# A change to a kernel

A Trainium2 kernel in raw Bass. Each change is traced through the code before it is run; then its result is given, and at the end why.

## The inputs

From the reference program:

~~~python
D_MODEL = 1024
BATCH = 1
SEQ = 512
DEPTH = 1
D_MIX = D_MODEL
HEAD_DIM = 64
N_Q_HEADS = 8
N_KV_HEADS = 2
Q_PER_KV = N_Q_HEADS // N_KV_HEADS
D_ATTN = N_Q_HEADS * HEAD_DIM
D_CONV = D_MIX - D_ATTN
CONV_WIDTH = 31
WINDOW = 128
BLOCK = 128
N_BUCKETS = 32
MAX_EXACT = N_BUCKETS // 2
MAX_DISTANCE = 128
D_FF = int(math.ceil(8 * D_MODEL / 3 / 256) * 256)
EPS = 1e-6
D_Q = N_Q_HEADS * HEAD_DIM
D_KV = N_KV_HEADS * HEAD_DIM
D_IN = D_Q + 2 * D_KV + 2 * D_CONV
A_GROUPS = 4
A_GROUP_DIM = 128
A_WIDTH = A_GROUPS * A_GROUP_DIM
CHUNK = 128
N_HEADS = 4
HEAD_DIM_2 = 128
B_WIDTH = N_HEADS * HEAD_DIM_2
KV_LATENT = 256
ROT_DIM = HEAD_DIM_2 // 4
IDX_HEADS = 4
IDX_DIM = 64
IDX_ROT = IDX_DIM // 4
TOPK_MAX = 256
Q_BLOCK = 128
ROPE_THETA = 500000.0
N_BRANCHES = 2
PEER_HEADS = 8
PEER_KEY_DIM = 256
PEER_HALF = PEER_KEY_DIM // 2
N_KEYS = 128
N_EXPERTS = N_KEYS * N_KEYS
PEER_TOPK = 16
PEER_BLOCK = 128
IN_WIDTH = sum(SPLITS)
_drawn_inputs = setup_inputs
def setup_inputs(seed=0):
    out = dict(first_inputs(seed))
    for name, value in second_inputs(seed + 1).items():
        if name != "x":
            out[name + "_2"] = value
    return out
def setup_inputs(seed=0):
    import zlib
    import numpy as np
    out = dict(_drawn_inputs(seed))
    spreads = {}
    factors = {'conv_ln_b': 3.159,
     'attn_sinks': 7.174,
     'norm1_g_2': 5.615,
     'v_norm_g_2': 25.198,
     'v_norm_b_2': 24.584,
     'spatial_b_2': 2.785,
     'kv_norm_g_2': 8.0,
     'q_norm_g_2': 8.0,
     'k_norm_g_2': 8.0,
     'norm2_g_2': 56.396}
    for name, (base, spread) in spreads.items():
        noise = np.random.default_rng([zlib.crc32(name.encode()), seed]).standard_normal(out[name].shape)
        drawn = base * np.exp(spread * noise) if base else spread * noise
        out[name] = __import__('jax').numpy.asarray(drawn.astype(out[name].dtype))
    for name, factor in factors.items():
        out[name] = (out[name] * factor).astype(out[name].dtype)
    return out
~~~

## The kernel

This version passes the check below. Parts that the changes do not touch are left out, as marked.

~~~python
import math
from contextlib import ExitStack
import numpy as np
import concourse.bass as bass
from concourse import mybir
F32 = mybir.dt.float32
F32R = mybir.dt.float32r
I32 = mybir.dt.int32
U32 = mybir.dt.uint32
ALU = mybir.AluOpType
ACT = mybir.ActivationFunctionType
AX_X = mybir.AxisListType.X
P = 128
T = 512
NT = T // P
D = 1024
# ... lines 17 to 21 left out
NH = 8
WIN = 128
BUCKETS = 32
TAPS = 31
CC = 4
# ... lines 27 to 73 left out
NR, NW = 3, 3
# ... lines 75 to 84 left out
    after = min(slot, GATE_UPS) + max(min(slot, ups) - GATE_UPS, 0)
# ... lines 86 to 106 left out
def block_pair_kernel(nc, A, onehot_rows, inv_freq, out):
    ctx = ExitStack()
    with ctx:
# ... lines 110 to 112 left out
        def s(name):
            if name not in sems:
                sems[name] = ctx.enter_context(nc.semaphore(name))
            return sems[name]
        banks = [ctx.enter_context(nc.psum_tensor(f"bank{b}", [P, 512], F32)) for b in range(8)]
        number = {}
        def bank_of(key):
            return banks[number[key] % 8]
        def wait_full(eng, key):
            n = number[key]
            eng.wait_ge(s(f"full{n % 8}"), n // 8 + 1)
            return banks[n % 8]
        def wait_read(eng, key):
            n = number[key]
            eng.wait_ge(s(f"free{n % 8}"), n // 8 + 1)
        def frees(key):
            return s(f"free{number[key] % 8}")
        units = []
        unit_at = {}
        def unit(key, k, n, parts):
            unit_at[key] = len(units)
# ... lines 134 to 137 left out
        QT = NH * HD // P
        def mixing(name, first, c):
            unit((name, c), KD, P, [(0, win[first + c])])
        gates_at, values_at = QT + 2 + CC, QT + 2
        for c in range(2):
# ... lines 143 to 154 stand in the diff
            rows_unit("wo", A["w_out"], 0, i)
        for c in range(2):
            unit(("pw", c), CC, 2 * P, [(0, A["w_conv_pw"][c])])
        for i in range(2, 4):
# ... lines 159 to 192 left out
        def heads_of(i, per):
            first = (i % 2) * (NH // 2) + (i // 2) * per
            return slice(first, first + per)
# ... lines 196 to 198 left out
        ident = sb("ident", [P, P])
# ... lines 200 to 232 left out
        VROWS = [("mix_pre", KD), ("ffn_pre", KD), ("norm1", KD), ("norm2", KD),
                 ("dw_b", CC), ("ln_g", CC), ("ln_b", CC)]
# ... lines 235 to 241 left out
        with ExitStack() as sc:
            hpad = sb("hpad", [P, CC, TAPS - 1 + T], F32, sc)
            cacc = sb("cacc", [P, CC, T], F32, sc)
            sg = sb("sg", [P, 2, T], F32, sc)
            kk = sb("kk", [P, T], F32, sc)
            vT = sb("vT", [P, T], F32, sc)
            v1 = sb("v1", [P, NT, P], F32, sc)
            q1 = sb("q1", [P, 4, T], F32, sc)
            biasT = sb("biasT", [P, NH, 2 * P], F32, sc)
            sc1 = sb("sc1", [P, 2, NH, 2 * P], F32, sc)
            pT1 = sb("pT1", [P, NH, 2, P], F32, sc)
            sinkb = sb("sinkb", [P, NH], F32, sc)
            st1 = sb("st1", [P, 2, 8, NH], F32, sc)
            relb = sb("relb", [BUCKETS + 1, NH], F32, sc)
# ... lines 256 to 263 stand in the diff
        with ExitStack() as sc:
            fH = sb("fH", [P, KF, T], F32R, sc)
            fL = sb("fL", [P, KF, T], F32R, sc)
        conv_out = fH[:, 9:21, :]
# ... lines 268 to 307 left out
        half_sum, row_sum, half_mean, y_root, y_rec, h_sum, h_root, h_rec = (rst[:, i, :] for i in range(8))
# ... lines 309 to 361 left out
        gain_row = xn[:, :, :].rearrange("p a n -> p (a n)")
        gate_cells = gd.rearrange("x p (t a) -> (x p t) a", a=1)
        u_rows = A["peer_u_rows"]
        v_rows = A["peer_v_2"].rearrange("x p a d -> (x p) (a d)")
# ... lines 366 to 372 stand in the diff
                eng.wait_ge(s("w_beside"), BESIDE_TAPS.index(u) + 1)
            elif u in NORM_LOWS:
                eng.wait_ge(s("w_norm"), NORM_LOWS.index(u) + 1)
            elif u < LOW_BY_DVE:
# ... lines 377 to 381 left out
        def _(pe):
            taken = [0]
            def take(*key):
                n = taken[0]
                taken[0] += 1
                number[key] = n
                if n >= 8:
                    pe.wait_ge(s(f"free{n % 8}"), n // 8)
                return banks[n % 8]
            def full(last, *key):
                last.then_inc(s(f"full{number[key] % 8}"), 1)
            def split(out, wh, wl, xh, xl, first, last, begins=False):
                mm = pe.matmul(out, wh, xh, start=first, stop=False)
# ... lines 395 to 397 left out
                return pe.matmul(out, wl, xh, start=False, stop=last)
            def unit_views(key):
                u = unit_at[key]
# ... lines 401 to 403 left out
            def project(key, out, k0=0, col=0, cols=P, first=True, last=True, x0=0, ready=None, tokens=T, xh=XH, xl=XL,
                        between=None):
                wh, wl = unit_views(key)
                n = units[unit_at[key]][0]
                for k in range(n):
                    if ready:
                        pe.wait_ge(s(ready[0]), ready[1] + k + 1)
                    mm = split(out, wh[:, k, col:col + cols], wl[:, k, col:col + cols], xh[:, x0 + k, 0:tokens],
                               xl[:, x0 + k, 0:tokens],
                               first and k == 0, last and k == n - 1, begins=k == 0 and col == 0)
# ... lines 414 to 416 left out
            def tile(unit_key, key, tokens=T, **kw):
                out = take(*key)
                full(project(unit_key, out[:, 0:tokens], tokens=tokens, **kw), *key)
# ... lines 420 to 438 left out
            def by_halves(n, keys, between=None):
                outs = {}
                def part(i, half):
                    unit_key, key = keys[i]
# ... lines 443 to 462 left out
            def rows_part(name, h, i, outs, xs, last, made, tokens=range(NT), begins=True, ready=None):
                wh, wl = unit_views((name, h, i))
                xh, xl = xs(i)
                for t in tokens:
                    tok = slice(t * P, (t + 1) * P)
                    if i == 0:
                        outs[t] = take(*made, h, t)
                    for j in range(2):
# ... lines 471 to 473 left out
                        mm = split(outs[t][:, :], xh[:, k, tok], xl[:, k, tok], wh[:, j, :], wl[:, j, :], k == 0,
                                   k == 2 * last + 1, begins=begins and j == 0 and t == tokens[0])
                    if i == last:
                        full(mm, *made, h, t)
            def rows_tail(name, outs, xs, last, made):
                for t in range(NT):
                    rows_part(name, 1, last - 1, outs, xs, last, made, (t,), t == 0)
                    rows_part(name, 1, last, outs, xs, last, made, (t,), t == NT - 1)
            def rows_of(name, made, xs, last, first=0, outs=None, ready=None):
                outs = outs or {}
                for i in range(first, last + 1):
                    rows_part(name, 0, i, outs, xs, last, made, ready=ready)
                outs = {}
                for i in range(last - 1):
                    rows_part(name, 1, i, outs, xs, last, made)
                rows_tail(name, outs, xs, last, made)
            def prepare():
                pe.wait_ge(s("ident_made"), 2)
                pe.wait_ge(s("ones_made"), 2)
                for at in range(WARM):
                    pe.transpose(banks[7][:, at % 4 * P:(at % 4 + 1) * P], ident[:, :], ident[:, :])
            def bias_rows():
                pe.wait_ge(s("relb_padded"), 1)
                pe.wait_ge(s("relb_landed"), 32)
                out = take("brow")
                full(pe.matmul(out[0:NH, 0:SKEW], relb[:, :], oneh[:, :], start=True, stop=True), "brow")
            def spread_roots():
                pe.wait_ge(s("diag_made"), NT)
                out = take("spread")
                full(pe.matmul(out[:, :], ones[:, :], rt[:, :], start=True, stop=True), "spread")
            def first_projections():
                bias_rows()
                tile(("cg", 0), ("cg", 0), ready=("x_split", 0))
                tile(("ca", 0), ("ca", 0))
# ... lines 508 to 527 stand in the diff
                per = 512 // w
                for i in range(NH // per):
                    out = take("sc", b, i)
                    for j in range(per):
                        h = heads_of(i, per).start + j
                        half = half_of(h)
                        mm = pe.matmul(out[:, j * w:(j + 1) * w], q1[half, h % 4, b * P:(b + 1) * P],
                                       kk[half, k0:k0 + w], start=True, stop=True)
                    full(mm, "sc", b, i)
            def probs_turned(b):
                kts = [1] if b == 0 else [0, 1]
                pe.wait_ge(s("probs"), b + 1)
                for i in range(NH // 2):
                    out = take("pT", b, i)
                    for j in range(2):
                        for kt in kts:
                            w = (kt if b else 0) * P
                            mm = pe.transpose(out[:, (2 * j + kt) * P:(2 * j + kt + 1) * P],
                                              sc1[:, b % 2, 2 * i + j, w:w + P], ident[:, :])
                    full(mm, "pT", b, i)
# ... lines 548 to 553 stand in the diff
                    half = half_of(h)
                    for kt in kts:
                        mm = pe.matmul(out[half, (h % 4) * P:(h % 4 + 1) * P], v1[:, b - 1 + kt, half],
                                       pT1[:, h, kt, :], start=kt == kts[0], stop=kt == 1)
                full(mm, "o", b)
            def last_chunk_taps(g):
                w0, w1 = TAP_GROUPS[g]
                out = take("cv", g)
                for w in range(w0, w1):
                    pe.wait_ge(s("diags_made"), w + 1)
                    if w == 0:
                        pe.wait_ge(s("gated"), 2 * CC)
                    mm = pe.matmul(out[:, :], tap_diag[w % len(tap_diag)], hpad[:, CC - 1, w:w + T], start=w == w0,
                                   stop=w == w1 - 1)
                full(mm, "cv", g)
# ... lines 569 to 587 stand in the diff
            def conv_tail(mix):
# ... lines 589 to 598 stand in the diff
                    wait_read(pe, ("o", b))
                rows_part("wo", 0, 0, mix, mixed, 3, ("rows", 0), (0, 1))
                square_sum()
                rows_part("wo", 0, 0, mix, mixed, 3, ("rows", 0), (2, 3), False)
                rows_part("wo", 0, 1, mix, mixed, 3, ("rows", 0))
                for c in range(2):
                    for j in range(2):
                        out = take("pw", 2 * c + j)
                        mm = project(("pw", c), out[:, :], col=j * P, x0=4,
                                     ready=("conv_lo", 0) if c == j == 0 else None)
                        full(mm, "pw", 2 * c + j)
            def mix_out(mix):
                rows_of("wo", ("rows", 0), mixed, 3, 2, mix, lambda k: wait_read(pe, ("pw", k - CC)) if k >= CC else None)
# ... lines 612 to 618 left out
            def natural(name, between):
                def part(j, tokens, begins=True):
                    wh, wl = unit_views((name, j))
                    for t in tokens:
# ... lines 623 to 629 left out
                        if j == 3:
                            full(mm, name, t)
                if name == "ci":
                    turned(2, 0)
                    outs = [take(name, t) for t in tiles_of(0)]
# ... lines 635 to 637 left out
                    outs += [take(name, t) for t in tiles_of(1)]
# ... lines 639 to 882 left out
        def _(sp):
            def stream(u):
# ... lines 885 to 887 left out
                for col, src in parts:
                    dst = wraw[:, u % NR, 0:k * n].rearrange("p (k n) -> p k n", k=k)[:, :, col:col + src.shape[2]]
                    sp.dma_start(dst, src).then_inc(s(f"w_landed{u % NR}"), 16)
# ... lines 891 to 898 left out
            sp.dma_start(taps[:, 0:TAPS * CC], A["conv_dw"]).then_inc(s("taps_landed"), 16)
# ... lines 900 to 929 left out
            def load_weighing(x):
# ... lines 931 to 933 left out
                    sp.wait_ge(s(f"a_out{x % NAC}"), 16 * (x // NAC + 1))
                    sp.dma_start(ar[:, x % NAG, :], ad[x]).then_inc(s(f"ag_landed{x % NAG}"), 16)
                if x >= NAG:
                    sp.dma_start(gr[:, x % NAG, :], gd[x]).then_inc(
                        s(f"ag_landed{x % NAG}"), 16)
            for u in range(6, unit_at[("u", 0)]):
                stream(u)
                if u == unit_at[("q", 0)]:
                    bias_spread()
                if u == unit_at[("q", 2)]:
                    bias_back()
# ... lines 945 to 951 stand in the diff
                        sp.wait_ge(s("zeros_made"), 1)
                    half, x = (u - unit_at[("wg", 4)]) // 4 % 2, (u - unit_at[("wg", 4)]) // 8 * 2 * ZBLOCKS
                    sp.dma_start(gd[x:x + 2 * ZBLOCKS, :, half * ZRUN:(half + 1) * ZRUN].rearrange("x p t -> p x t"),
                                 zeros[:, :].unsqueeze(1).to_broadcast([P, 2 * ZBLOCKS, ZRUN])).then_inc(
                                     s("zeroed"), 16)
                if u == unit_at[("wg", 3)]:
# ... lines 958 to 967 left out
            for u in range(unit_at[("u", 0)], unit_at[("u", NEXP - 1)] + 1):
                stream(u)
                if u == unit_at[("wq", 4)]:
                    wait_read(sp, ("xt", 3, 1, KD // 2 - 1))
                    sp.dma_start(gain_row, A["norm2_row"].partition_broadcast(P)).then_inc(s("gain_row_landed"), 16)
                for x in range(NEXP):
                    if unit_at[("u", x)] == u:
# ... lines 975 to 982 left out
            for x in range(NEXP):
                stream(unit_at[("e", x)])
# ... lines 985 to 990 left out
        def _(pool):
            pool.memset(ones[:, :], 1.0).then_inc(s("ones_made"), 1)
            pool.memset(eps[:, :], EPS).then_inc(s("ones_made"), 1)
            pool.memset(ident[:, :], 0.0).then_inc(s("ident_made"), 1)
# ... lines 995 to 1048 left out
        def _(act):
            cast = [0]
            arrived = [0] * NR
            def cast_to(key_or_u, ahead=2):
                u1 = key_or_u if type(key_or_u) is int else unit_at[key_or_u] + ahead
                while cast[0] <= min(u1, len(units) - 1):
                    u = cast[0]
                    k, n, parts = units[u]
                    arrived[u % NR] += 16 * len(parts)
                    act.wait_ge(s(f"w_landed{u % NR}"), arrived[u % NR])
                    if u >= NW:
                        act.wait_ge(s("w_begun"), u - NW + 2)
                    act.activation(WH[:, u % NW, 0:k * n], wraw[:, u % NR, 0:k * n], ACT.Copy).then_inc(s("w_hi"), 1)
                    cast[0] += 1
            def root_mean(m, n=D):
                ss = wait_full(act, ("ss", m))
                act.activation(rt[:, :], ss[:, :], ACT.Sqrt, bias=eps[:, 0:1], scale=1.0 / n).then_inc(frees(("ss", m)), 1)
# ... lines 1066 to 1079 left out
            def row_root(j, t):
                act.wait_ge(s("rows_squared"), 8 * j + 4 + t + 1)
                act.wait_ge(s("half_means"), j + 1)
                act.activation(y_root[:, t:t + 1], row_sum[:, t:t + 1], ACT.Sqrt, bias=half_mean[:, t:t + 1],
                               scale=1.0 / D).then_inc(s("y_roots"), 1)
            def norm_root(n, t):
# ... lines 1086 to 1094 left out
                act.activation(h_root[:, t:t + 1], h_sum[:, t:t + 1], ACT.Sqrt, bias=eps[:, 0:1],
                               scale=1.0 / D).then_inc(s("norm_roots"), 1)
            def high_half(n, half, gain, chunks=range(KD)):
                tok = half_of_tokens(half)
                for c in chunks:
                    src = wait_full(act, ("xt", n, half, c // 2))
                    at = c % 2 * HALF
                    act.activation(XH[:, c, tok], src[:, at:at + HALF], ACT.Copy, scale=vcol(gain, c)).then_inc(
                        s("x_hi"), 1)
            def prepare():
# ... lines 1105 to 1110 left out
                cast_to(0)
                for c in range(KD):
                    act.wait_ge(s(f"xt_landed{c}"), 16)
                    act.activation(XH[:, c, :], y[:, c, :], ACT.Copy, scale=vcol("mix_pre", c)).then_inc(s("xt_hi"), 1)
                cast_to(1)
# ... lines 1116 to 1118 left out
                cast_to(2)
                norm_root(0, 2)
                norm_root(0, 3)
            def spread_roots():
                src = wait_full(act, ("spread",))
                act.activation(rstd[:, :], src[:, :], ACT.Copy).then_inc(frees(("spread",)), 1)
            def bias_rows():
                src = wait_full(act, ("brow",))
                act.activation(brow, src[0:NH, 0:SKEW], ACT.Copy).then_inc(frees(("brow",)), 1)
            def sigmoid(c):
                wait_read(act, ("cg", c))
                act.activation(sg[:, c % 2, :], sg[:, c % 2, :], ACT.Sigmoid).then_inc(s("sigmoids"), 1)
            def first_projections():
                cast_to(("ca", 0))
                cast_to(("cg", 1))
                spread_roots()
                sigmoid(0)
                cast_to(("ca", 1))
# ... lines 1137 to 1156 stand in the diff
                    if w >= len(tap_diag):
                        g = next(n for n, (w0, w1) in enumerate(TAP_GROUPS) if w0 <= w - len(tap_diag) < w1)
                        wait_full(act, ("cv", g))
                    at = w * CC + CC - 1
                    act.activation(tap_diag[w % len(tap_diag)], ident[:, :], ACT.Copy,
                                   scale=taps[:, at:at + 1]).then_inc(s("diags_made"), 1)
                    diags[0] = w + 1
            def attention():
                def exps(b):
                    w = P if b == 0 else 2 * P
                    st = st1[:, b % 2]
                    act.wait_ge(s("sink_gap"), b + 1)
                    for h in range(NH):
                        act.activation(sc1[:, b % 2, h, 0:w], sc1[:, b % 2, h, 0:w], ACT.Exp, bias=st[:, 1, h:h + 1],
                                       accum_out=st[:, 2, h:h + 1])
# ... lines 1172 to 1182 stand in the diff
                        kt0 = 1 if b == 0 else 0
                        if b and i == 0:
                            wait_full(act, ("o", b - 1))
# ... lines 1186 to 1192 stand in the diff
                                   ACT.Copy).then_inc(s("att_hi"), 1)
            def conv_tail():
                cast_to(("wo", 0, 1), 0)
                for c in range(CC):
                    act.wait_ge(s("centred"), c + 1)
                    square(c, cacc[:, c, :])
                root_mean(1, CC * P)
                cast_to(("pw", 0), 0)
                for c in range(CC):
# ... lines 1202 to 1204 left out
                    act.activation(XH[:, 4 + c, :], cacc[:, c, :], ACT.Copy).then_inc(s("conv_hi"), 1)
                cast_to(("pw", 1), 1)
                for c in range(CC):
                    src = wait_full(act, ("pw", c))
                    act.activation(conv_out[:, 4 + c, :], src[:, :], ACT.Copy).then_inc(s("pw_hi"), 1)
            def rows_and_norm(name, j, last, gain):
                n = j + 1
                root_table()
                if j < 2:
                    cast_to((name, 0, last), 1)
                    for t in range(NT):
                        row_square(j, 0, t)
                cast_to((name, 1, last), 1)
# ... lines 1218 to 1223 left out
                cast_to((name, 1, last), 2)
# ... lines 1225 to 1227 left out
                cast_to((name, 1, last), 3)
                if n == 3:
                    for q in range(4):
                        src = wait_full(act, ("sk", q))
                        act.activation(skT[:, 4 * q:4 * q + 4, :].rearrange("p a b -> p (a b)"), src[:, :],
                                       ACT.Copy).then_inc(frees(("sk", q)), 1)
# ... lines 1234 to 1236 left out
            def feed_forward():
                def high(c):
                    wait_read(act, ("fu", c))
                    act.activation(fH[:, c, :], ff[:, c % 2, :], ACT.Copy).then_inc(s("f_hi"), 1)
# ... lines 1241 to 1255 left out
            def root(dst, src, n, signal):
                act.activation(dst, src, ACT.Sqrt, bias=eps[:, 0:1], scale=1.0 / n).then_inc(s(signal), 1)
            def second_projections():
# ... lines 1259 to 1263 left out
                for t in range(NT):
# ... lines 1265 to 1267 left out
                    act.activation(ck[:, t, :], src[:, 0:256], ACT.Copy).then_inc(frees(("ci", t)), 1)
# ... lines 1269 to 1272 left out
                act.activation(kwT[:, :], src[0:68, :], ACT.Copy).then_inc(frees(("kw", 0)), 1)
# ... lines 1274 to 1277 left out
                def index_relu(b):
                    n = (b + 1) * P
                    for h in range(4):
# ... lines 1281 to 1283 left out
                        act.activation(rl[:, h % 2, 0:n], src[:, 0:n], ACT.Relu, scale=HD ** -0.5).then_inc(
# ... lines 1285 to 1289 left out
                act.activation(widx[:, :, :], kw[:, :, 64:68], ACT.Copy, scale=0.5).then_inc(frees(("kwn", 0)), 1)
                u2(1)
                u2(2)
                for h in range(3):
                    src = wait_full(act, ("iT", h))
                    act.activation(qiT[:, h, :], src[:, :], ACT.Copy).then_inc(frees(("iT", h)), 1)
                for j in range(2):
                    src = wait_full(act, ("cT", j))
                    act.activation(cnT[:, j, :], src[:, :], ACT.Copy).then_inc(frees(("cT", j)), 1)
                u2(3)
                index_relu(1)
                for i in range(2):
# ... lines 1302 to 1304 left out
                    act.activation(vv[:, 2 * i:2 * i + 2, :], kv[:, :, 1, :], ACT.Copy).then_inc(frees(("kv", i)), 1)
# ... lines 1306 to 1309 left out
                for t in range(NT):
                    src = wait_full(act, ("qn", t))
                    act.activation(qk[:, t, 0:4, :], src[:, :].rearrange("p (h d) -> p h d", h=4), ACT.Copy).then_inc(
                        frees(("qn", t)), 1)
                src = wait_full(act, ("wT", 0))
                act.activation(wT[:, :, :], src[:, :].rearrange("p (g n) -> p g n", g=GR), ACT.Copy).then_inc(
# ... lines 1316 to 1333 left out
            def sparse_attention():
                def heads():
                    for h in range(5):
                        src = wait_full(act, ("hT", h))
                        act.activation(qkT[:, h, :], src[:, :], ACT.Copy).then_inc(frees(("hT", h)), 1)
# ... lines 1339 to 1345 left out
                def exps(b):
                    act.wait_ge(s("amax"), b + 1)
                    for h in range(4):
                        last = act.activation(att[b][:, h, :], att[b][:, h, :], ACT.Exp, bias=amax[b % 2][:, h:h + 1],
                                              accum_out=ansum[b % 2][:, h:h + 1])
                    last.then_inc(s("exps2"), 1)
                def branch_a():
# ... lines 1353 to 1355 left out
                    for c in range(4):
                        act.activation(aH[:, c, :], ug[:, c, :], ACT.Copy).then_inc(s("branch_a_hi"), 1)
                def probs(b):
                    for kt in range(b + 1):
# ... lines 1360 to 1362 left out
                        act.activation(pT2[:, kt, :, :].rearrange("p h q -> p (h q)"), src[:, :], ACT.Copy).then_inc(
                            frees(("pT2", b, kt)), 1)
                def values(b):
                    src = wait_full(act, ("yb", b))
                    act.activation(bH[:, :, b * P:(b + 1) * P], src[:, :].rearrange("p (h q) -> p h q", h=4),
                                   ACT.Copy).then_inc(s("branch_b_hi"), 1)
# ... lines 1369 to 1394 left out
            def merge_and_out():
                def high(c):
                    act.wait_ge(s("merged"), c + 1)
                    act.activation(XH[:, c, :], gt[:, c, :], ACT.Copy).then_inc(s("merged_hi"), 1)
# ... lines 1399 to 1414 left out
            def choose_experts():
                def sub(hp):
# ... lines 1417 to 1419 left out
                    act.activation(subs[:, hp % 4, :, :].rearrange("p a b -> p (a b)"), src[:, :], ACT.Copy).then_inc(
                        frees(("sub", hp)), 1)
                for hp in range(2 * PH):
                    cast_to(("wq", hp), 2)
                    for p in (0, 1) if hp == 0 else () if hp == 1 else (hp,):
# ... lines 1425 to 1427 left out
                        act.activation(qq[:, p % 2, :], src[:, :], ACT.Copy).then_inc(frees(("q2", p)), 1)
# ... lines 1429 to 1439 left out
            def up_and_gates():
                for x in range(2 * PH * UP_BY_PART, NEXP):
                    if x == FIRST_GATE_UP - UP_AFTER_SEL:
                        for t in range(TSCAT // P, NTD):
# ... lines 1444 to 1447 left out
                            act.activation(gcol[:, tok], src[:, 2 * P:3 * P], ACT.Copy).then_inc(frees(("sel", t)), 1)
# ... lines 1449 to 1459 left out
            def copy_gates(four):
# ... lines 1461 to 1465 left out
                act.activation(Gs[:, tt % 2, :, at:at + TOK4].rearrange("p i t -> p t i"),
                               src[:, :].rearrange("p (t i) -> p t i", t=TOK4), ACT.Copy).then_inc(frees(("gm", four)), 1)
# ... lines 1468 to 1471 left out
            def activate_rows(slot):
                for n, (first, end) in enumerate(((0, UP_ROWS_1), (UP_ROWS_1, UP_ROWS_2))):
                    if slot == slot_after_row(end - 1) + 2:
                        act.wait_ge(s("rows_used"), end)
                        act.activation(gdot[:, first:end], gdot[:, first:end], ACT.Gelu_apprx_tanh).then_inc(
                            s("rows_active"), 1)
            def high_weighed(x):
# ... lines 1479 to 1481 left out
                act.activation(GH[:, x % NGA, :], ga[:, x % 2, :], ACT.Copy).then_inc(s("ga_hi"), 1)
# ... lines 1483 to 1503 left out
        def _(dve):
            links = [0]
            def link(ins):
                links[0] += 1
                ins.then_inc(s("dve_link"), 1)
                dve.wait_ge(s("dve_link"), links[0])
            def step(ins):
                ins.then_inc(s("dve_link"), 1)
# ... lines 1512 to 1516 left out
            def scale_rows(n, t):
                dve.wait_ge(s("norm_roots"), n * NT + t + 1)
                link(dve.reciprocal(h_rec[:, t:t + 1], h_root[:, t:t + 1]))
                dve.tensor_scalar(yN[:, t, :], hN[:, t, :], h_rec[:, t:t + 1], None, ALU.mult).then_inc(s("rows_scaled"), 1)
# ... lines 1521 to 1571 left out
            def prepare():
# ... lines 1573 to 1585 left out
                link(dve.reciprocal(h_rec, h_root))
                for t in range(NT):
                    dve.tensor_scalar(rt[:, t * P:(t + 1) * P], ident[:, :], h_rec[:, t:t + 1], None, ALU.mult).then_inc(
                        s("diag_made"), 1)
                dve.tensor_scalar(rq[:, :], h_rec, HD ** -0.5, None, ALU.mult).then_inc(s("dve_link"), 1)
                links[0] += 1
                low(3, s("w_beside"))
            def gate(c):
                src = wait_full(dve, ("cg", c))
                if c == 0:
                    wait_read(dve, ("spread",))
                if c >= 2:
                    dve.wait_ge(s("gated"), 2 * c - 2)
                dve.tensor_tensor(sg[:, c % 2, :], src[:, :], rstd[:, :], ALU.mult).then_inc(frees(("cg", c)), 1)
            def value(c):
                src = wait_full(dve, ("ca", c))
                at = hpad[:, c, TAPS - 1:]
                dve.tensor_tensor(at, src[:, :], rstd[:, :], ALU.mult).then_inc(frees(("ca", c)), 1)
            def gated(c):
                wait_read(dve, ("ca", c))
                dve.wait_ge(s("sigmoids"), c + 1)
                at = hpad[:, c, TAPS - 1:]
                dve.tensor_tensor(at, at, sg[:, c % 2, :], ALU.mult).then_inc(s("gated"), 2)
            before = {}
            def tap(c, w):
                odd = c == 2 and w % 2
                acc, lane = (y[:, 0, :], "odd") if odd else (cacc[:, c, :], c)
                if w == 0:
                    dve.wait_ge(s("gated"), 2 * c + 2)
                    if c == 0:
                        dve.wait_ge(s("taps_landed"), 16)
                    before[lane] = step(dve.tensor_scalar(acc, hpad[:, c, 0:T], taps[:, c:c + 1], vcol("dw_b", c),
                                                          ALU.mult, ALU.add))
                    return
                scale = taps[:, w * CC + c:w * CC + c + 1]
# ... lines 1621 to 1627 stand in the diff
                    dve.wait_ge(s("dve_link"), step(done))
                    dve.tensor_tensor(acc, acc, y[:, 0, :], ALU.add).then_inc(s("conv_done"), 1)
                elif w == TAPS - 1:
                    done.then_inc(s("conv_done"), 1)
                else:
                    before[lane] = step(done)
            def convolution():
                alone = 2 * TAPS_PER_UNIT - 3
                order = [(0, w) for w in range(alone)]
                for w in range(TAPS):
# ... lines 1638 to 1643 stand in the diff
                        tap(c, w)
                gate(0)
                value(0)
                low(4, s("w_beside"))
                gated(0)
                some(TAPS_PER_UNIT - 3)
                gate(1)
                low(5, s("w_beside"))
                some(TAPS_PER_UNIT - 1)
                value(1)
                gated(1)
                low(6, s("w_beside"))
                some(TAPS_PER_UNIT - 2)
                src = wait_full(dve, ("kk", 0))
                dve.tensor_tensor(kk[:, :], src[:, :], rstd[:, :], ALU.mult).then_inc(frees(("kk", 0)), 1)
                for u in range(7, 14):
# ... lines 1660 to 1667 stand in the diff
                dve.wait_ge(s("sinks_landed"), 16)
                def logits(b):
                    w = P if b == 0 else 2 * P
                    per = 512 // w
# ... lines 1672 to 1686 left out
                def normalise(b):
                    w = P if b == 0 else 2 * P
                    st = st1[:, b % 2]
                    dve.wait_ge(s("exps"), b + 1)
                    link(dve.tensor_tensor(st[:, 5, :], st[:, 2, :], st[:, 4, :], ALU.add))
                    link(dve.reciprocal(st[:, 6, :], st[:, 5, :]))
                    pr = sc1[:, b % 2, :, 0:w]
                    dve.tensor_tensor(pr, pr, st[:, 6, :].unsqueeze(2).to_broadcast([P, NH, w]), ALU.mult).then_inc(
                        s("probs"), 1)
                def att_low(b):
                    dve.wait_ge(s("att_hi"), b + 1)
                    src = wait_full(dve, ("o", b))
                    to = slice(b * P, (b + 1) * P)
                    dve.tensor_tensor(XL[:, 0:4, to], src[:, :].rearrange("p (c q) -> p c q", c=4),
                                      XH[:, 0:4, to].bitcast(F32), ALU.subtract).then_inc(frees(("o", b)), 1)
                def last_chunk(g):
                    src = wait_full(dve, ("cv", g))
                    at = cacc[:, CC - 1, :]
                    if g == 0:
                        done = dve.tensor_scalar(at, src[:, :], vcol("dw_b", CC - 1), None, ALU.add)
                    else:
                        wait_read(dve, ("cv", g - 1))
# ... lines 1709 to 1738 stand in the diff
                dve.tensor_scalar(cln[:, 0, :], src[:, :], 1.0 / (CC * P), None, ALU.mult).then_inc(frees(("cmean", 0)), 1)
                wait_read(dve, ("cmean", 0))
                for c in range(CC):
                    dve.tensor_tensor(cacc[:, c, :], cacc[:, c, :], cln[:, 0, :], ALU.subtract).then_inc(s("centred"), 1)
                inverse_root(1)
                for c in range(CC):
                    dve.scalar_tensor_tensor(out=cacc[:, c, :], in0=cacc[:, c, :], scalar=vcol("ln_g", c),
                                             in1=rstd[:, :], op0=ALU.mult, op1=ALU.mult).then_inc(s("ln_scaled"), 1)
                for c in range(CC):
# ... lines 1748 to 1750 left out
                for c in range(CC):
# ... lines 1752 to 1789 left out
            def rotate(x, half, at, heads, signal=None):
# ... lines 1791 to 1799 left out
                last = dve.tensor_tensor(x2, tmp[2], tmp[3], ALU.add)
                last.then_inc(signal, 1) if signal else link(last)
# ... lines 1802 to 1813 left out
            def index_sums(b):
                n = (b + 1) * P
                sc = isc[b]
                for h in range(4):
# ... lines 1818 to 1821 left out
                    else:
                        dve.wait_ge(s("index_added"), 4 * (b - 1) + h)
                        add = dve.scalar_tensor_tensor(out=sc, in0=rl[:, h % 2, 0:n], scalar=w, in1=sc,
# ... lines 1825 to 1836 left out
            def head_norms():
# ... lines 1838 to 1841 left out
                for t in range(NT):
# ... lines 1843 to 1845 left out
                    last = dve.tensor_reduce(kss[:, 5 * t:5 * t + 5], sqs, AX_X, ALU.add)
                last.then_inc(s("k_squares"), 1)
# ... lines 1848 to 1941 left out
            def merge_and_out():
                def gated(name, c):
                    at = c if name == "wa" else KD + c
                    wait_read(dve, ("gt", at))
                    src = wait_full(dve, (name, c))
                    dve.tensor_tensor(gt[:, at, :], src[:, :], gt[:, at, :], ALU.mult).then_inc(frees((name, c)), 1)
# ... lines 1948 to 1966 left out
            def best16(src, work, values, indices, made, ranked):
                first, rest, second = {}, {}, {}
                for t in range(NT):
                    if made:
                        dve.wait_ge(s("dve_link"), made[t])
# ... lines 1972 to 1974 left out
                for t in range(NT):
                    dve.wait_ge(s("dve_link"), first[t])
# ... lines 1977 to 1979 left out
                for t in range(NT):
                    dve.wait_ge(s("dve_link"), rest[t])
                    second[t] = step(dve.max(values(t, 1), work(t)))
                for t in range(NT):
                    dve.wait_ge(s("dve_link"), second[t])
                    last = dve.max_index(indices(t, 1), values(t, 1), work(t))
                last.then_inc(s("ranked"), 1)
            def choose_experts():
# ... lines 1988 to 2017 left out
                def rank_number(h):
                    dve.wait_ge(s("dve_link"), split_at[h])
                    split_at[h] = step(dve.tensor_copy(bitf[:, h % 2, :, :].rearrange("p a n -> p (a n)"),
                                                       bits[:, h % 2, :, :].rearrange("p a n -> p (a n)")))
                def rank_difference(h):
                    dve.wait_ge(s("dve_link"), split_at[h])
# ... lines 2024 to 2028 left out
                def ranks(h):
                    dve.wait_ge(s("dve_link"), split_at[h])
# ... lines 2031 to 2081 left out
                dve.wait_ge(s("dve_link"), first_copied)
# ... lines 2083 to 2105 left out
                dve.wait_ge(s("dve_link"), expert)
# ... lines 2107 to 2258 left out
    for name, value in list(laid.items()) + [("onehot_rows", onehot), ("inv_freq", inv)]:
# ... lines 2260 to 2266 left out
~~~

## The check

Each version is built for the chip and then run in the instruction-level simulator with its race detector on. The run must end, and the outputs must be finite and agree with the reference within bounds. A version can fail by a data race, a semaphore race, a deadlock, NaN or inf, wrong values, a read of memory that it has not written, or a refusal by the build. The simulator fills memory that was never written with NaN and refuses most reads of bytes that still belong to an earlier tile.

## Change 1, to the kernel above

~~~diff
--- before.py
+++ after.py
@@ -143,12 +143,15 @@
             mixing("cg", gates_at, c)
             mixing("ca", values_at, c)
         mixing("kk", QT, 0)
+        for c in range(2):
+            mixing("q", 0, c)
+        mixing("cg", gates_at, 2)
+        mixing("ca", values_at, 2)
+        for c in range(2, 4):
+            mixing("q", 0, c)
+        mixing("cg", gates_at, 3)
         mixing("v", QT + 1, 0)
-        for c in range(4):
-            mixing("q", 0, c)
-        for name, first in (("cg", gates_at), ("ca", values_at)):
-            for c in range(2, CC):
-                mixing(name, first, c)
+        mixing("ca", values_at, 3)
         def rows_unit(name, w, h, i):
             unit((name, h, i), 2, 512, [(0, w[h][:, 2 * i:2 * i + 2, :])])
         for i in range(2):
@@ -256,8 +259,8 @@
             oneh = sb("oneh", [BUCKETS + 1, SKEW], F32, sc)
             cln = sb("cln", [P, 2, T], F32, sc)
         tap_diag = [tile[:, a, m * P:(m + 1) * P] for tile in (xn, cln) for a in range(2) for m in range(4)]
-        diags_plan = [3, 3, 3, 3, 4, 8, 7]
-        TAP_GROUPS = [(0, 8), (8, 16), (16, 24), (24, TAPS)]
+        diags_plan = [4, 4, 4, 4, 8]
+        TAP_GROUPS = [(0, 8), (8, 16), (16, 24)]
         brow = sc1[:, :, :, :].rearrange("p a h n -> p (a h n)")[0:NH, 0:SKEW]
         row_dram = nc.dram_tensor("bias_rows", (1, NH * SKEW), F32).ap()
         skew_dram = nc.dram_tensor("skew_rows", (P, NH * SKEW), F32).ap()
@@ -366,7 +369,7 @@
         LOW_BY_DVE = unit_at[("u", FIRST_GATE_UP)]
         NORM_LOWS = [unit_at[key] + j for key in (("wg", 0), ("ci", 0), ("wq", 0)) for j in (1, 2)]
         BESIDE_TAPS = [u for u in range(unit_at[("ca", CC - 1)] + 1)
-                       if u not in (unit_at[("q", 1)], unit_at[("q", 3)], unit_at[("cg", 3)], unit_at[("ca", 3)])]
+                       if u not in (unit_at[("cg", 2)], unit_at[("q", 2)], unit_at[("cg", 3)], unit_at[("ca", 3)])]
         TAPS_PER_UNIT = 5
         def wait_low(eng, u):
             if u in BESIDE_TAPS:
@@ -508,20 +511,17 @@
                 tile(("cg", 1), ("cg", 1), between=(1, spread_roots))
                 tile(("ca", 1), ("ca", 1))
                 tile(("kk", 0), ("kk", 0))
-                tile(("v", 0), ("vT", 0))
-                for c in range(4):
-                    tile(("q", c), ("q", c))
-                    if c == 0:
-                        wait_read(pe, ("vT", 0))
-                        out = take("v", 0)
-                        for t in range(NT):
-                            mm = pe.transpose(out[:, t * P:(t + 1) * P], vT[:, t * P:(t + 1) * P], ident[:, :])
-                        full(mm, "v", 0)
-                for c in range(2, CC):
-                    tile(("cg", c), ("cg", c))
+                for key in (("q", 0), ("q", 1), ("cg", 2), ("ca", 2), ("q", 2), ("q", 3), ("cg", 3)):
+                    tile(key, key)
+            def turned_v():
+                wait_read(pe, ("vT", 0))
+                out = take("v", 0)
+                for t in range(NT):
+                    mm = pe.transpose(out[:, t * P:(t + 1) * P], vT[:, t * P:(t + 1) * P], ident[:, :])
+                full(mm, "v", 0)
             def scores(b):
                 if b == 0:
-                    for key in (("kk", 0), ("v", 0)) + tuple(("q", c) for c in range(4)):
+                    for key in (("kk", 0),) + tuple(("q", c) for c in range(4)):
                         wait_read(pe, key)
                 w = P if b == 0 else 2 * P
                 k0 = max(b - 1, 0) * P
@@ -548,6 +548,8 @@
             def weighted_values(b):
                 kts = [1] if b == 0 else [0, 1]
                 out = take("o", b)
+                if b == 0:
+                    wait_read(pe, ("v", 0))
                 for h in range(NH):
                     if h % 2 == 0:
                         wait_read(pe, ("pT", b, h // 2))
@@ -569,19 +571,19 @@
             def attention():
                 scores(0)
                 scores(1)
-                for c in range(2, CC):
-                    tile(("ca", c), ("ca", c))
+                tile(("v", 0), ("vT", 0))
+                tile(("ca", 3), ("ca", 3))
+                turned_v()
                 probs_turned(0)
                 scores(2)
                 weighted_values(0)
+                probs_turned(1)
                 last_chunk_taps(0)
-                probs_turned(1)
-                last_chunk_taps(1)
                 scores(3)
                 weighted_values(1)
                 for b in range(2, NT):
                     probs_turned(b)
-                    last_chunk_taps(b)
+                    last_chunk_taps(b - 1)
                     weighted_values(b)
             def mixed(i):
                 return (XH, XL) if i < 2 else (conv_out[:, 0:KD, :], conv_out[:, 4:4 + KD, :])
@@ -589,10 +591,7 @@
                 out = take("cmean", 0)
                 take("ss", 1)
                 for c in range(CC):
-                    if c < CC - 1:
-                        pe.wait_ge(s("conv_done"), c + 1)
-                    else:
-                        wait_read(pe, ("cv", NT - 1))
+                    pe.wait_ge(s("conv_done"), c + 1)
                     mm = pe.matmul(out[:, :], ones[:, :], cacc[:, c, :], start=c == 0, stop=c == CC - 1)
                 full(mm, "cmean", 0)
                 for b in range(NT):
@@ -945,7 +944,7 @@
                 if u == unit_at[("ci", 0)] + 2:
                     second_inputs()
                 if u == unit_at[("wo", 0, 2)]:
-                    wait_full(sp, ("cv", NT - 1))
+                    wait_full(sp, ("cv", NT - 2))
                     sp.dma_start(gain_row, A["mix_post_row"].partition_broadcast(P)).then_inc(s("post_row_landed"), 16)
                 if u >= unit_at[("wg", 4)] and (u - unit_at[("wg", 4)]) % 4 == 0 and u < unit_at[("wg", 4)] + 4 * (NEXP // ZBLOCKS):
                     if u == unit_at[("wg", 4)]:
@@ -1137,20 +1136,20 @@
                 sigmoid(1)
                 cast_to(("kk", 0))
                 act.wait_ge(s("taps_landed"), 16)
-                for key, dst in [(("vT", 0), vT[:, :])] + [(("q", c), q1[:, c, :]) for c in range(4)]:
-                    cast_to(("v", 0) if key == ("vT", 0) else key)
-                    src = wait_full(act, key)
-                    act.activation(dst, src[:, :], ACT.Copy).then_inc(frees(key), 1)
+                def query(c):
+                    cast_to(("q", c))
+                    src = wait_full(act, ("q", c))
+                    act.activation(q1[:, c, :], src[:, :], ACT.Copy).then_inc(frees(("q", c)), 1)
                     last_chunk_diags()
-                    if key == ("q", 0):
-                        src = wait_full(act, ("v", 0))
-                        for t in range(NT):
-                            last = act.activation(v1[:, t, :], src[:, t * P:(t + 1) * P], ACT.Copy,
-                                                  scale=h_rec[:, t:t + 1])
-                        last.then_inc(frees(("v", 0)), 1)
-                for c in range(2, CC):
-                    cast_to(("cg", c))
-                    sigmoid(c)
+                query(0)
+                query(1)
+                cast_to(("cg", 2))
+                cast_to(("ca", 2))
+                sigmoid(2)
+                query(2)
+                query(3)
+                cast_to(("cg", 3))
+                sigmoid(3)
             diags, stages = [0], iter(diags_plan)
             def last_chunk_diags():
                 for w in range(diags[0], diags[0] + next(stages, 0)):
@@ -1172,11 +1171,18 @@
                     act.activation(st[:, 4, :], st[:, 3, :], ACT.Exp).then_inc(s("exps"), 1)
                     if b == NT - 1:
                         root_table()
-                    if b < 2:
-                        cast_to(("ca", 2 + b))
                 exps(0)
+                cast_to(("v", 0))
+                src = wait_full(act, ("vT", 0))
+                act.activation(vT[:, :], src[:, :], ACT.Copy).then_inc(frees(("vT", 0)), 1)
+                exps(1)
+                cast_to(("ca", 3))
+                src = wait_full(act, ("v", 0))
+                for t in range(NT):
+                    last = act.activation(v1[:, t, :], src[:, t * P:(t + 1) * P], ACT.Copy, scale=h_rec[:, t:t + 1])
+                last.then_inc(frees(("v", 0)), 1)
                 for b in range(NT):
-                    if b + 1 < NT:
+                    if 1 <= b < NT - 1:
                         exps(b + 1)
                     for i in range(NH // 2):
                         src = wait_full(act, ("pT", b, i))
@@ -1186,7 +1192,7 @@
                         act.activation(pT1[:, 2 * i:2 * i + 2, kt0:2, :],
                                        src[:, :].rearrange("p (h t q) -> p h t q", h=2, t=2)[:, :, kt0:2, :],
                                        ACT.Copy).then_inc(frees(("pT", b, i)), 1)
-                    if b < 2:
+                    if b == 1:
                         last_chunk_diags()
                     src = wait_full(act, ("o", b))
                     act.activation(XH[:, 0:4, b * P:(b + 1) * P], src[:, :].rearrange("p (c q) -> p c q", c=4),
@@ -1621,7 +1627,10 @@
                 if odd and w == 1:
                     before[lane] = step(dve.tensor_scalar(acc, hpad[:, c, w:w + T], scale, None, ALU.mult))
                     return
-                dve.wait_ge(s("dve_link"), before[lane])
+                if c == 3 and lane not in before:
+                    wait_read(dve, ("cv", NT - 2))
+                else:
+                    dve.wait_ge(s("dve_link"), before[lane])
                 done = dve.scalar_tensor_tensor(out=acc, in0=hpad[:, c, w:w + T], scalar=scale, in1=acc, op0=ALU.mult,
                                                 op1=ALU.add)
                 if w == TAPS - 1 and c == 2:
@@ -1638,6 +1647,7 @@
                     order += [(0, w + alone)] if w + alone < TAPS else []
                     order += [(1, w)]
                 order += [(2, w) for w in range(TAPS)]
+                order += [(3, w) for w in range(TAP_GROUPS[-1][1], TAPS)]
                 left = iter(order)
                 def some(n):
                     for c, w in [pair for _, pair in zip(range(n), left)]:
@@ -1660,8 +1670,12 @@
                     if u in BESIDE_TAPS:
                         low(u, s("w_beside"))
                     some(TAPS_PER_UNIT if u in BESIDE_TAPS else TAPS_PER_UNIT + 2)
-                    if u >= 12:
-                        gate(u - 10)
+                    if u == unit_at[("cg", 2)] + 2:
+                        gate(2)
+                    if u == unit_at[("ca", 2)] + 2:
+                        value(2)
+                        gated(2)
+                gate(3)
                 return some
             def attention(some):
                 dve.wait_ge(s("bias_landed"), 16)
@@ -1709,30 +1723,28 @@
                         done = dve.tensor_tensor(at, at, src[:, :], ALU.add)
                     done.then_inc(frees(("cv", g)), 1)
                 logits(0)
-                some(3)
+                some(2)
                 logits(1)
                 normalise(0)
-                value(2)
-                gated(2)
-                some(3)
                 value(3)
                 gated(3)
+                some(6)
+                normalise(1)
                 logits(2)
-                normalise(1)
-                some(5)
                 att_low(0)
+                some(4)
                 last_chunk(0)
-                some(6)
                 normalise(2)
+                some(4)
                 logits(3)
-                some(8)
+                att_low(1)
+                some(4)
                 last_chunk(1)
-                att_low(1)
                 normalise(3)
+                att_low(2)
+                some(4)
+                last_chunk(2)
                 some(CC * TAPS)
-                last_chunk(2)
-                att_low(2)
-                last_chunk(3)
                 att_low(3)
             def conv_tail():
                 src = wait_full(dve, ("cmean", 0))
~~~

### Trace

1. Hunks in order.
 - Unit table: the new order of `cg`, `ca`, `kk`, `q`, `v` sets every `unit_at` number.
 - `diags_plan` becomes [4,4,4,4,8], and `TAP_GROUPS` covers taps 0..23.
 - `BESIDE_TAPS` excludes other names.
 - PE `first_projections` runs q0 q1 cg2 ca2 q2 q3 cg3; the v turn moves to `turned_v`.
 - PE `scores` drops its wait on `("v",0)`; `weighted_values` gains it.
 - PE `attention`: v, ca3 and `turned_v` after scores(1); three `cv` groups.
 - PE `conv_tail`: every chunk waits on `conv_done`.
 - SP waits on `("cv", NT - 2)`.
 - ACT projections and attention are reordered, with `vT`/`v1` copies after exps(0) and exps(1).
 - DVE `tap`, `order`, the projection loop and `attention`: chunk 3 taps 24..30 move to DVE.

2. Unit numbers. The first loop gives cg0=0, ca0=1, cg1=2, ca1=3, and kk is 4. The old order continued v=5, q0=6, q1=7, q2=8, q3=9, cg2=10, cg3=11, ca2=12, ca3=13. The new one is q0=5, q1=6, cg2=7, ca2=8, q2=9, q3=10, cg3=11, v=12, ca3=13. The starting point 0 agrees with `low(4)`, `low(5)`, `low(6)` and `range(7, 14)` on DVE.

3. Do the low halves keep their owners? Old exclusions: q1=7, q3=9, cg3=11, ca3=13. New: cg2=7, q2=9, cg3=11, ca3=13. The set {7,9,11,13} is identical, so DVE still makes 8, 10 and 12 in its loop.

4. PE consumption against units: q0, q1, cg2, ca2, q2, q3, cg3, then v, ca3 in `attention`. That is 5..13 in order, so the three weight slots rotate correctly.

5. Can ACT's casts stall? Cast u waits `w_begun` at u-1, meaning unit u-2 has begun. query(0) casts 7 (q0 must begin), query(1) 8, `cast_to(("cg",2))` 9, ca2 10, q2 11, q3 12, cg3 13. Each needed unit begins from earlier casts and lows. After exps(0), `cast_to(("v",0))` casts 14 and needs v begun; PE reaches v after scores(1), whose takes need old tiles freed.

6. Banks. With brow=0: cg0 1, ca0 2, cg1 3, spread 4, ca1 5, kk 6, q0 7, q1 8, cg2 9, ca2 10, q2 11, q3 12, cg3 13, sc(0) 14-15, sc(1) 16-19, vT 20, ca3 21, v 22. Take 17 needs cg2 freed: `gate(2)` at u=9. Take 18 needs ca2: `value(2)` at u=10. Take 21 needs cg3: `gate(3)` after the loop. Take 22 needs sc(0,0), which logits(0) reads on DVE. None of these loops back to PE.

7. Does DVE's u=10 stage close a cycle? `low(10)` needs cast 10, which needs ca2 begun, which needs low 8, made at u=8. `gated(2)` needs sigmoid 3, and ACT runs `sigmoid(2)` after cast 10 and after `gate(2)` at u=9. It proceeds.

8. Could a chunk-3 tap be popped before `last_chunk(2)` and block on `wait_read(dve, ("cv", NT - 2))`? The order holds 7 + 55 + 31 = 93 taps before (3,24). Pops: 2+4+3 = 9, then 3×5 + 4×7 = 43, making 52. In attention 2+6+4+4+4+4 = 24, making 76 when `last_chunk(2)` runs. 76 is below 93, so the wait finds its increment already issued. The first chunk-3 tap takes the new branch because lane 3 is absent from `before`; w=25..30 use `before[3]`.

9. Diagonals. Four queries build 16, filling `tap_diag`'s 16 slots. The call at b=1 builds 16..23, with g=0, after `wait_full(act, ("cv", 0))`. PE issues cv0 after probs_turned(1) and before weighted_values(1); ACT reaches the call after the pT(1) copies. Reuse of slots 0..7 is therefore ordered. Those slots are in `xn`, last read by cv2, and SP's post-row DMA into `gain_row` waits for cv2.

10. `conv_done` on chunk 3: tap (3,30) takes `elif w == TAPS - 1` and raises it to 4, after chunks 0, 1 and 2. PE's wait of c+1 = 4 is met.

11. The v move: `v1` is written by ACT before it frees `("v",0)`, and PE waits `wait_read(pe, ("v", 0))` before its first use in o0. `vT` is copied before `turned_v` reads it. Dropping the wait in `scores` leaves no uncovered reader.

12. Which unchanged lines use the moved unit numbers as triggers? SP has `for u in range(6, unit_at[("u", 0)]):` with `if u == unit_at[("q", 0)]:` then `bias_spread()`, and `if u == unit_at[("q", 2)]:` then `bias_back()`. Before, q0=6 fired on the loop's first trip and q2=8 on its third. Now q2=9 fires on the fourth trip, but q0=5 lies below the first value, 6. No trip matches, so this call of `bias_spread` is never emitted.

13. Is it emitted elsewhere? Units 0..5 are streamed in lines left out; the only printed call is the one above, and the diff adds none. The bodies of both helpers are left out as well. Among the printed pieces are `brow` in SBUF, `row_dram`, `skew_dram`, and DVE's `dve.wait_ge(s("bias_landed"), 16)` in front of logits(0).

14. Consequence. The names and buffers point to spread filling `skew_dram` and back bringing the skewed rows into `biasT`. The Trainium skill's DMA page says that a DMA reading what an earlier DMA wrote must wait on that DMA's completion semaphore, since sharing a queue does not order them. The passing version therefore needs a wait between the two helpers' transfers. If it stands in `bias_back`, SP blocks at u=9 on an increment nobody issues. Units 10 onward are then not streamed, ACT waits on `w_landed` for cast 10, and PE and DVE stop behind it.

15. If that wait stood at the end of `bias_spread` instead, `bias_back` would read DRAM rows never written. Two helpers three units apart suggest the first starts a transfer and the second waits for it, so the hang is the likelier form.

16. Weighing. The tap split, banks, diagonals and v move close by their lines. The trigger `u == unit_at[("q", 0)]` with q0=5 and a loop from 6 is certain on every schedule and loses the bias spread. The forecast is a deadlock, with a read of unwritten bias data as the lesser possibility because the helper bodies are left out.

Verdict before the run: it deadlocks (chance of passing: 4 in 100).

### Result

The version deadlocked.

~~~text
DeadlockException: Deadlock detected!
simulate(): machine quiescent with 40 timeline(s) still parked — deadlock:
  core 0 I-11489: parked on SemWait { wait: SyncWait { sync_type: semaphore, id: 167, ant_name: Some("skew_out"), wait_mode: sem_ge_imm, wait_value: Some(16), wait_reg: None }, receive_overhead_ns: 0 }
  core 0 I-13126: parked on SemWait { wait: SyncWait { sync_type: semaphore, id: 188, ant_name: Some("w_hi"), wait_mode: sem_ge_imm, wait_value: Some(12), wait_reg: None }, receive_overhead_ns: 8 }
  core 0 I-15156: parked on SemWait { wait: SyncWait { sync_type: semaphore, id: 158, ant_name: Some("w_landed1"), wait_mode: sem_ge_imm, wait_value: Some(64), wait_reg: None }, receive_overhead_ns: 4 }
  core 0 I-18248: parked on SemWait { wait: SyncWait { sync_type: semaphore, id: 188, ant_name: Some("w_hi"), wait_mode: sem_ge_imm, wait_value: Some(11), wait_reg: None }, receive_overhead_ns: 11 }
  core 0 I-355: parked on SemWait { wait: SyncWait { sync_type: semaphore, id: 105, ant_name: Some("w_beside"), wait_mode: sem_ge_imm, wait_value: Some(9), wait_reg: None }, receive_overhead_ns: 29 }
[cut]
~~~

## Trying a fix

Steps 12 to 14 found it. The wait for `skew_out` at 16 is likely `bias_back` on SP at u=9. `w_landed1` at 64 is unit 10, the fourth on slot 1; `w_hi` at 11 is its cast, and `w_beside` at 9 its low half. The trigger must name unit 6, now `("q", 1)`.

~~~diff
--- before.py
+++ after.py
@@ -938,5 +938,5 @@
             for u in range(6, unit_at[("u", 0)]):
                 stream(u)
-                if u == unit_at[("q", 0)]:
+                if u == unit_at[("q", 1)]:
                     bias_spread()
                 if u == unit_at[("q", 2)]:
~~~

With q1=6 the first trip of SP's loop issues `bias_spread` again, right after unit 6 as in the passing version, and `bias_back` follows at u=9 before any wait for `bias_landed`. No count changes. The banks, the casts and the chunk-3 tap split recount without a cycle through `weighted_values` and `att_low`. The remaining risk is a second fault or a race in left-out lines that the early stop hid. Chance of passing: 85 in 100.

The patched version passed the check.

The run confirms that keying `bias_spread()` to `("q", 1)` = 6 cures the fault; it does not test `bias_back()` at another unit, and the patched version was not run on a chip. The unit order and overlap of change 1 stay. "The trigger must name unit 6" is too strong: units 7 and 8 also lie inside the loop and before `bias_back()` at 9, though neither was run. That the `skew_out` wait sits in `bias_back`, and its increment in `bias_spread`, is inferred: the bodies of both helpers are left out.

## Why change 1 failed

The deciding rule comes from the code: a helper triggered by unit equality runs only if the loop reaches that number. In the kernel before change 1, q0 was 6 and q2 was 8, both inside `range(6, unit_at[("u", 0)])`. Change 1 made q0 5, below that range, and q2 9, still inside it, so `bias_back()` ran without `bias_spread()`. A chip would hang too, since the Trainium skill's page on hangs lists unsatisfiable semaphore waits as a cause; not run.

The trace in hindsight. The forecast was right, and step 12 decided it. Steps 13 to 15 rested on left-out helper bodies; the result bears out the hang of step 14, and step 15's alternative, a read of unwritten rows, did not occur.

Step 7's "It proceeds" does not hold for this version: unit 10 is never streamed, so its cast never comes, as step 14 itself says. Step 5's "Each needed unit begins from earlier casts and lows" fails for the same reason: without cast 10, q3, which is unit 10, never begins, and cast 12 needs it begun. In the patched version both hold. Step 15's "three units apart" matches neither order: the triggers were two units apart before the change (6 and 8), and their numbers are four apart after it (5 and 9). The forecast does not rest on that count. The counts of 93 taps, 52 and 76 pops, the 16 slots and the bank numbers recount correctly. The trace named no second fault beside this one, and the patched version showed none.

To carry over. When a change reorders a numbered list of units, recompute the number behind every unchanged `u == unit_at[...]` trigger and check that it still lies inside the range of the loop that tests it.
